# A change to a kernel

A Trainium2 kernel in Tile. Each change is traced through the code before it is run; then its result is given, and at the end why.

## The inputs

From the reference program:

~~~python
D_MODEL = 2048
BATCH = 1
SEQ = 256
DEPTH = 2
N_A = DEPTH // 2
N_B = DEPTH - N_A
POOL_WINDOWS = (2, 4, 8, 16)
N_POOL_GROUPS = len(POOL_WINDOWS)
POOL_GROUP = D_MODEL // N_POOL_GROUPS
N_DIFF_HEADS = D_MODEL // 256
DIFF_HEAD_DIM = D_MODEL // N_DIFF_HEADS // 2
V_HEAD_DIM = 2 * DIFF_HEAD_DIM
ROT_DIM = DIFF_HEAD_DIM // 4
ROPE_THETA = 500000.0
Q_BLOCK = 128
D_FF = -(-8 * D_MODEL // (3 * 256)) * 256
EPS = 1e-6
kernel_name = "yoco_pool_diffattn_hybrid"
_drawn_inputs = setup_inputs
def setup_inputs(seed: int = 0) -> dict:
    key = jax.random.key(seed)
    ks = jax.random.split(key, 20)
    f32 = jnp.float32
    D = D_MODEL
    def gain(k, shape):
        return 1.0 + 0.05 * jax.random.normal(k, shape, f32)
    return {
        "x": jax.random.normal(ks[0], (BATCH, SEQ, D), f32),
        "norm_mix_pre": gain(ks[1], (DEPTH, D)),
        "norm_mix_post": gain(ks[2], (DEPTH, D)),
        "norm_ffn_pre": gain(ks[3], (DEPTH, D)),
        "norm_ffn_post": gain(ks[4], (DEPTH, D)),
        "w_pool": jax.random.normal(ks[5], (N_A, N_POOL_GROUPS, POOL_GROUP, POOL_GROUP), f32) * POOL_GROUP ** -0.5,
        "pool_scale": 1.0 + 0.1 * jax.random.normal(ks[6], (N_A, D), f32),
        "kv_norm": gain(ks[7], (D,)),
        "w_kv": jax.random.normal(ks[8], (D, 2 * D), f32) * D ** -0.5,
        "w_q": jax.random.normal(ks[9], (N_B, D, D), f32) * D ** -0.5,
        "lambda_q1": 0.1 * jax.random.normal(ks[10], (N_B, DIFF_HEAD_DIM), f32),
        "lambda_k1": 0.1 * jax.random.normal(ks[11], (N_B, DIFF_HEAD_DIM), f32),
        "lambda_q2": 0.1 * jax.random.normal(ks[12], (N_B, DIFF_HEAD_DIM), f32),
        "lambda_k2": 0.1 * jax.random.normal(ks[13], (N_B, DIFF_HEAD_DIM), f32),
        "subln_gain": gain(ks[14], (N_B, V_HEAD_DIM)),
        "w_o": jax.random.normal(ks[15], (N_B, D, D), f32) * D ** -0.5,
        "w_ffn_gate": jax.random.normal(ks[16], (DEPTH, D, D_FF), f32) * D ** -0.5,
        "w_ffn_up": jax.random.normal(ks[17], (DEPTH, D, D_FF), f32) * D ** -0.5,
        "w_ffn_down": jax.random.normal(ks[18], (DEPTH, D_FF, D), f32) * D_FF ** -0.5,
    }
def setup_inputs(seed=0):
    import zlib
    import numpy as np
    out = dict(_drawn_inputs(seed))
    spreads = {}
    factors = {}
    for name, (base, spread) in spreads.items():
        noise = np.random.default_rng([zlib.crc32(name.encode()), seed]).standard_normal(out[name].shape)
        drawn = base * np.exp(spread * noise) if base else spread * noise
        out[name] = __import__('jax').numpy.asarray(drawn.astype(out[name].dtype))
    for name, factor in factors.items():
        out[name] = (out[name] * factor).astype(out[name].dtype)
    return out
~~~

## The kernel

This version passes the check below.

~~~python
import math
from contextlib import ExitStack
import numpy as np
import concourse.bass as bass
import concourse.tile as tile
from concourse import mybir
from concourse.masks import make_identity
from concourse._compat import with_exitstack
F32 = mybir.dt.float32
F32R = mybir.dt.float32r
I32 = mybir.dt.int32
AF = mybir.ActivationFunctionType
ALU = mybir.AluOpType
AX = mybir.AxisListType
PSUM = bass.MemoryType.PSUM
P = 128
D = 2048
S = 256
NT = D // P
DFF = 5632
FT = DFF // P
NH = 8
HD = 128
VD = 256
ROT = 32
CB = 512
KC = 2
AHEAD = 3
WINDOWS = (2, 4, 8, 16)
EPS = 1e-6
SPAN = 144
LAMBDA_INIT = 0.8 - 0.6 * math.exp(-0.3 * 1)
SCALE = HD ** -0.5
MASKED = -1e30
LAM = 5 * NT + 2
NCOL = LAM + 4
RSQRT_SEED = float(0x5F3759DF)
@with_exitstack
def yoco_kernel(ctx: ExitStack, tc: tile.TileContext, ins, out):
    nc = tc.nc
    const = ctx.enter_context(tc.tile_pool(name="const", bufs=1))
    hlp = ctx.enter_context(tc.tile_pool(name="hlp", bufs=70))
    wp = ctx.enter_context(tc.tile_pool(name="wp", bufs=3))
    tmp = ctx.enter_context(tc.tile_pool(name="tmp", bufs=2))
    tiny = ctx.enter_context(tc.tile_pool(name="tiny", bufs=2))
    psm = ctx.enter_context(tc.tile_pool(name="psm", bufs=6, space=PSUM))
    pss = ctx.enter_context(tc.tile_pool(name="pss", bufs=2, space=PSUM))
    count = [0]
    def uid(s):
        count[0] += 1
        return f"{s}_{count[0]}"
    def slot(dtype=F32):
        return hlp.tile([P, 512], dtype, tag="hl", name=uid("hl"))
    def bank():
        return psm.tile([P, 512], F32, tag="mm", name=uid("mm"))
    def side():
        return pss.tile([P, 512], F32, tag="ms", name=uid("ms"))
    def half(tag="h", bufs=8):
        return tmp.tile([P, 256], F32, tag=tag, name=uid(tag), bufs=bufs)
    def small(n, tag, dtype=F32, bufs=2):
        return tiny.tile([P, n], dtype, tag=tag, name=uid(tag), bufs=bufs)
    xrow = [[slot() for _ in range(4)] for _ in range(2)]
    x_in = ins["x"][0]
    for c in range(4):
        for tb in range(2):
            nc.sync.dma_start(xrow[tb][c], x_in[tb * P:(tb + 1) * P, c * CB:(c + 1) * CB])
    band = []
    for i in range(2):
        band.append(slot()[:, :2 * (SPAN + 16)].rearrange("p (g u) -> p g u", g=2))
        nc.sync.dma_start(band[i], ins["band"][:, 2 * i:2 * i + 2, :])
    cols = const.tile([P, NCOL], F32, name="cols")
    nc.gpsimd.dma_start(cols, ins["cols"])
    ident = const.tile([P, P], F32, name="ident")
    make_identity(nc, ident)
    ones = const.tile([P, P], F32, name="ones")
    nc.gpsimd.memset(ones, 1.0)
    eps = const.tile([P, 1], F32, name="eps")
    nc.vector.memset(eps, EPS)
    mask = const.tile([P, 2 * P], F32, name="mask")
    nc.gpsimd.memset(mask, 0.0)
    nc.gpsimd.affine_select(
        out=mask[:, P:], in_=mask[:, P:], compare_op=ALU.is_ge, fill=MASKED,
        base=0, pattern=[[-1, P]], channel_multiplier=1,
    )
    specs = []
    def add_block(w, rows, c0):
        for r in range(0, rows, KC * P):
            specs.append(w[r:r + KC * P, c0:c0 + CB].rearrange("(kt p) n -> p kt n", p=P))
    for g in range(4):
        add_block(ins["w_pool"][0, g], CB, 0)
    def add_ffn(l):
        for b in range(DFF // CB):
            add_block(ins["w_ffn_gate"][l], D, b * CB)
            add_block(ins["w_ffn_up"][l], D, b * CB)
        for b in range(4):
            add_block(ins["w_ffn_down"][l], DFF, b * CB)
    add_ffn(0)
    for b in range(4):
        add_block(ins["w_kv"], D, b * CB)
    for b in range(4):
        add_block(ins["w_q"][0], D, b * CB)
    for b in range(4):
        add_block(ins["w_kv"], D, D + b * CB)
    for b in range(4):
        add_block(ins["w_o"][0], D, b * CB)
    add_ffn(1)
    ready = []
    loaded = []
    def load_weights(upto):
        while len(loaded) < min(upto, len(specs)):
            raw = wp.tile([P, KC, CB], F32, tag="wr", name=uid("wr"), bufs=4)
            nc.sync.dma_start(raw, specs[len(loaded)])
            loaded.append(raw)
    gate = [None, None]
    def behind(i, ins):
        if gate[i] is not None:
            tc.add_manual_dep(
                ins.ins, gate[i].ins.name,
                mybir.DependencyInfo(mybir.DependencyClass.NoSync, mybir.DependencyReason.DATA), reason="queue")
    def stage_weights(upto):
        while len(ready) < min(upto, len(specs)):
            i = len(ready)
            load_weights(i + 1)
            src = loaded[i]
            loaded[i] = None
            wh = wp.tile([P, KC, CB], F32R, tag="wh", name=uid("wh"), bufs=AHEAD + 1)
            wl = wp.tile([P, KC, CB], F32R, tag="wl", name=uid("wl"), bufs=AHEAD + 1)
            behind(0, nc.scalar.copy(wh, src))
            behind(1, nc.vector.tensor_tensor(out=wl, in0=src, in1=wh.bitcast(F32), op=ALU.subtract))
            ready.append((wh, wl))
            load_weights(i + 3)
    used = [0]
    def take_weights():
        i = used[0]
        used[0] += 1
        got = ready[i]
        ready[i] = None
        return got
    def next_weights():
        stage_weights(used[0] + 1 + AHEAD)
        return take_weights()
    later = []
    def run_later(n=1):
        for _ in range(min(n, len(later))):
            later.pop(0)()
    def block_t(xs, feed=None):
        ps = [bank() for _ in range(4)]
        last = len(xs) - 1
        for k0 in range(0, len(xs), KC):
            if feed is not None:
                feed(k0)
            wh, wl = next_weights()
            for n in range(4):
                cols = slice(n * P, (n + 1) * P)
                for j in range(KC):
                    k = k0 + j
                    nc.tensor.matmul(ps[n], wh[:, j, cols], xs[k], start=(k == 0), stop=False)
                    nc.tensor.matmul(ps[n][:, S:], wl[:, j, cols], xs[k][:, :S], start=False, stop=(k == last))
            run_later()
        return ps
    def block_r(xs, done, feed=None, tail=0):
        ps = [bank() for _ in range(2)]
        end = len(xs) - 1
        def product(tb, k0, w):
            hi = slice(tb * P, (tb + 1) * P)
            lo = slice(S + tb * P, S + (tb + 1) * P)
            for j in range(KC):
                k = k0 + j
                nc.tensor.matmul(ps[tb], xs[k][:, hi], w[0][:, j, :], start=(k == 0), stop=False)
                nc.tensor.matmul(ps[tb], xs[k][:, hi], w[1][:, j, :], start=False, stop=False)
                nc.tensor.matmul(ps[tb], xs[k][:, lo], w[0][:, j, :], start=False, stop=(k == end))
        tail *= KC
        for k0 in range(0, len(xs) - tail, KC):
            if feed is not None:
                feed(k0)
            w = next_weights()
            for tb in range(2):
                product(tb, k0, w)
            run_later()
        if tail:
            k1 = len(xs) - tail
            ws = []
            stage_weights(used[0] + AHEAD + 1)
            for k0 in range(k1, len(xs), KC):
                if feed is not None:
                    feed(k0)
                ws.append(take_weights())
                product(0, k0, ws[-1])
            done(0, ps[0])
            for i, w in enumerate(ws):
                product(1, k1 + i * KC, w)
            done(1, ps[1])
        else:
            for tb in range(2):
                done(tb, ps[tb])
    def collect(ps, dst):
        s = half()
        nc.scalar.copy(s, ps[:, S:])
        nc.vector.tensor_tensor(out=dst, in0=ps[:, :S], in1=s, op=ALU.add)
    def split(dst, src, gain):
        hi, lo = dst[:, :S], dst[:, S:]
        if gain is None:
            i0 = nc.scalar.copy(hi, src)
            i1 = nc.vector.tensor_tensor(out=lo, in0=src, in1=hi.bitcast(F32), op=ALU.subtract)
        else:
            i0 = nc.scalar.mul(hi, src, gain)
            i1 = nc.vector.scalar_tensor_tensor(
                out=lo, in0=src, scalar=gain, in1=hi.bitcast(F32), op0=ALU.mult, op1=ALU.subtract)
        return i0, i1
    def rsqrt(src, scale, base=None, first=False):
        n = src.shape[1]
        a = small(n, "rs_a")
        if base is None:
            nc.vector.tensor_scalar(out=a, in0=src, scalar1=scale, scalar2=EPS, op0=ALU.mult, op1=ALU.add)
        else:
            nc.vector.scalar_tensor_tensor(out=a, in0=src, scalar=scale, in1=base, op0=ALU.mult, op1=ALU.add)
        sd = small(n, "rs_sd")
        i0 = nc.scalar.activation(sd, src, AF.Sqrt, bias=eps if base is None else base, scale=scale)
        y = small(n, "rs_y")
        nc.vector.reciprocal(y, sd)
        y2 = small(n, "rs_y2")
        nc.vector.tensor_tensor(out=y2, in0=y, in1=y, op=ALU.mult)
        u = small(n, "rs_u")
        nc.vector.scalar_tensor_tensor(out=u, in0=y2, scalar=-0.5, in1=a, op0=ALU.mult, op1=ALU.mult)
        r = small(n, "rs_r", bufs=8)
        i1 = nc.vector.scalar_tensor_tensor(out=r, in0=u, scalar=1.5, in1=y, op0=ALU.add, op1=ALU.mult)
        if first:
            gate[:] = [i0, i1]
        return r
    def spread(r):
        dg = half()
        for tb in range(2):
            nc.vector.tensor_scalar(
                out=dg[:, tb * P:(tb + 1) * P], in0=ident, scalar1=r[tb], scalar2=None, op0=ALU.mult)
        ps = side()
        nc.tensor.matmul(ps[:, :S], ones, dg, start=True, stop=True)
        return ps[:, :S]
    def gain_at(c0):
        return lambda k: cols[:, c0 + k:c0 + k + 1]
    mix_pre = [gain_at(0), gain_at(NT)]
    ffn_pre = [gain_at(2 * NT), gain_at(3 * NT)]
    kv_gain = gain_at(4 * NT)
    lam_p = small(2, "lam_p")
    for i in range(2):
        nc.vector.tensor_tensor(
            out=lam_p[:, i:i + 1], in0=cols[:, LAM + 2 * i:LAM + 2 * i + 1],
            in1=cols[:, LAM + 2 * i + 1:LAM + 2 * i + 2], op=ALU.mult)
    ps = side()
    nc.tensor.matmul(ps[:, 0:2], ones, lam_p, start=True, stop=True)
    lam_e = small(2, "lam_e")
    nc.scalar.activation(lam_e, ps[:, 0:2], AF.Exp)
    neg_lam = const.tile([P, 1], F32, name="neg_lam")
    nc.vector.tensor_tensor(out=neg_lam, in0=lam_e[:, 1:2], in1=lam_e[:, 0:1], op=ALU.subtract)
    nc.vector.tensor_scalar(out=neg_lam, in0=neg_lam, scalar1=-LAMBDA_INIT, scalar2=None, op0=ALU.add)
    nc.scalar.activation(small(2, "warm"), lam_e, AF.Sqrt)
    subln = const.tile([P, 2], F32, name="subln")
    nc.vector.tensor_scalar(out=subln, in0=cols[:, 5 * NT:5 * NT + 2], scalar1=1.0 - LAMBDA_INIT, scalar2=None, op0=ALU.mult)
    def on_rows(v):
        rows = [slot() for _ in range(4)]
        def load(c):
            nc.sync.dma_start(rows[c], v[c * CB:(c + 1) * CB].partition_broadcast(P))
        return rows, [lambda c=c: load(c) for c in range(4)]
    def mean_rsqrt(ss, first=False):
        ms = small(1, "ms")
        nc.vector.tensor_reduce(out=ms, in_=ss, axis=AX.X, op=ALU.add)
        return rsqrt(ms, 1.0 / D, None, first)
    def square(src, total):
        nc.scalar.activation(slot(), src, AF.Square, accum_out=total)
    def sums():
        return [small(4, "ss", bufs=4) for _ in range(2)]
    ss = sums()
    for c in range(4):
        square(xrow[0][c], ss[0][:, c:c + 1])
        nc.vector.scalar_tensor_tensor(
            out=slot(), in0=xrow[1][c], scalar=1.0, in1=xrow[1][c], op0=ALU.mult, op1=ALU.mult,
            accum_out=ss[1][:, c:c + 1])
    r = [mean_rsqrt(ss[tb], True) for tb in range(2)]
    bs0, bs1 = [], []
    for i in range(2):
        b0 = slot()[:, :2 * SPAN].rearrange("p (g u) -> p g u", g=2)
        b1 = slot()[:, :2 * P].rearrange("p (g u) -> p g u", g=2)
        nc.vector.tensor_scalar(
            out=b0[:, :, :16], in0=band[i][:, :, SPAN:], scalar1=r[0], scalar2=None, op0=ALU.mult)
        nc.vector.tensor_scalar(
            out=b0[:, :, 16:], in0=band[i][:, :, 16:SPAN], scalar1=r[0], scalar2=None, op0=ALU.mult)
        i1 = nc.vector.tensor_scalar(
            out=b1, in0=band[i][:, :, :P], scalar1=r[1], scalar2=None, op0=ALU.mult)
        if i == 0:
            gate[1] = i1
        bs0 += [b0[:, 0, :], b0[:, 1, :]]
        bs1 += [b1[:, 0, :], b1[:, 1, :]]
    stage_weights(1)
    scale_rows, loads = on_rows(ins["pool_scale"][0])
    post_rows, more = on_rows(ins["norm_mix_post"][0])
    xs = [slot(F32R) for _ in range(NT)]
    def windows(k):
        g = k // 4
        ps = side()
        sl = slice((k % 4) * P, (k % 4 + 1) * P)
        nc.tensor.matmul(
            ps[:, :SPAN], xrow[0][g][:, sl], bs0[g], start=True, stop=False, skip_group_check=True)
        nc.tensor.matmul(
            ps[:, P:S], xrow[1][g][:, sl], bs1[g], start=False, stop=True, skip_group_check=True)
        ins = split(xs[k], ps[:, :S], mix_pre[0](k))
        if k == 1:
            gate[:] = ins
    def add(m, r, tb, c, sl=slice(0, CB)):
        return nc.vector.scalar_tensor_tensor(
            out=xrow[tb][c][:, sl], in0=m[tb][c][:, sl], scalar=r[tb],
            in1=xrow[tb][c][:, sl], op0=ALU.mult, op1=ALU.add)
    def residual(m, r, rest, gain, keep=None):
        xs = [slot(F32R) for _ in range(NT)]
        done = [0, 0]
        def turn(i):
            ps = side()
            for j in range(2):
                k = 2 * i + j
                for tb in range(2):
                    nc.tensor.transpose(
                        out=ps[:, j * S + tb * P:j * S + (tb + 1) * P],
                        in_=xrow[tb][k // 4][:, (k % 4) * P:(k % 4 + 1) * P], identity=ident)
            for j in range(2):
                ins = split(xs[2 * i + j], ps[:, j * S:(j + 1) * S], gain(2 * i + j))
            if i == 0:
                gate[:] = ins
            if keep is not None:
                nc.vector.tensor_copy(keep[i], ps)
        def feed(k0):
            while done[1] < min(NT // 2, k0 // 2 + 2):
                i = done[1]
                while done[0] < min(NT // 2, i + 3 if i else 1):
                    j = done[0]
                    for tb in range(2):
                        piece = slice(j % 2 * 256, (j % 2 + 1) * 256)
                        if tb == 1:
                            add(m, r, tb, j // 2, piece)
                        elif j >= 2:
                            behind(1, add(m, r, tb, j // 2, piece))
                    done[0] += 1
                turn(i)
                while rest:
                    behind(1, rest.pop(0)())
                done[1] += 1
        ss2 = sums()
        r_row = half("r_row", 1)
        r_col = []
        def squares(c):
            for tb in range(2):
                square(xrow[tb][c], ss2[tb][:, c:c + 1])
        later[:0] = [lambda: None] + [lambda c=c: squares(c) for c in range(4)] + [
            lambda: r_col.extend(mean_rsqrt(ss2[tb]) for tb in range(2)),
            lambda: nc.scalar.copy(r_row, spread(r_col)),
        ]
        return xs, feed, r_row, r_col
    def project(blocks, gain_rows, scale_rows=None, feed=None, tail=2, ready=None):
        m = [[slot() for _ in range(4)] for _ in range(2)]
        ss = sums()
        r = [None, None]
        base = [None, None]
        rest = []
        def finish(c, tb, ps):
            src = ps
            if scale_rows is not None:
                src = m[tb][c]
                nc.vector.tensor_tensor(out=src, in0=ps, in1=scale_rows[c], op=ALU.mult)
            square(src, ss[tb][:, c:c + 1])
            if c == 2:
                base[tb] = small(1, "base")
                nc.vector.tensor_reduce(out=base[tb], in_=ss[tb][:, :3], axis=AX.X, op=ALU.add)
                nc.vector.tensor_scalar(
                    out=base[tb], in0=base[tb], scalar1=1.0 / D, scalar2=EPS, op0=ALU.mult, op1=ALU.add)
                nc.scalar.activation(small(1, "warm"), base[tb], AF.Sqrt)
            if c == 3:
                r[tb] = rsqrt(ss[tb][:, 3:], 1.0 / D, base[tb], True)
                rest.append(lambda: nc.vector.tensor_tensor(out=m[tb][c], in0=src, in1=gain_rows[c], op=ALU.mult))
                if ready is not None:
                    ready(tb, m, r, rest)
                elif tb == 0:
                    add(m, r, 0, 0)
            else:
                nc.vector.tensor_tensor(out=m[tb][c], in0=src, in1=gain_rows[c], op=ALU.mult)
        for c in range(4):
            block_r(blocks[c], lambda tb, ps: finish(c, tb, ps), feed and (lambda k0: feed(c, k0)),
                    tail if c == 3 else 0)
        return m, r, rest
    fed = [0]
    def feed_windows(g, k0):
        if k0 == 0:
            loads[g]()
            more[g]()
        while fed[0] < min(NT, 4 * g + k0 + 4):
            windows(fed[0])
            fed[0] += 1
    m, r, rest = project([xs[4 * g:4 * g + 4] for g in range(4)], post_rows, scale_rows, feed_windows)
    def hidden(xs, feed, r_row):
        hs = []
        for b in range(DFF // CB):
            ps = block_t(xs, feed if b == 0 else None)
            gates = []
            for n in range(4):
                gates.append(half("gr", 5))
                collect(ps[n], gates[n])
            for t in gates:
                nc.vector.tensor_tensor(out=t, in0=t, in1=r_row, op=ALU.mult)
                s = half()
                nc.scalar.activation(s, t, AF.Sigmoid)
                nc.vector.tensor_tensor(out=t, in0=t, in1=r_row, op=ALU.mult)
                nc.vector.tensor_tensor(out=t, in0=t, in1=s, op=ALU.mult)
            ps = block_t(xs)
            up = []
            for n in range(4):
                up.append(half())
                collect(ps[n], up[n])
            for n in range(4):
                nc.vector.tensor_tensor(out=up[n], in0=up[n], in1=gates[n], op=ALU.mult)
                h = slot(F32R)
                split(h, up[n], None)
                hs.append(h)
        return hs
    xs, feed, r_row, _ = residual(m, r, rest, ffn_pre[0])
    hs = hidden(xs, feed, r_row)
    post_rows, later[:0] = on_rows(ins["norm_ffn_post"][0])
    m, r, rest = project([hs] * 4, post_rows)
    xt = [slot() for _ in range(NT // 2)]
    xs, feed, r_row, r_col = residual(m, r, rest, kv_gain, xt)
    xq = [slot(F32R) for _ in range(NT)]
    for k in range(NT):
        later.append(lambda k=k: split(xq[k], xt[k // 2][:, (k % 2) * S:(k % 2 + 1) * S], mix_pre[1](k)))
    rope_c, rope_s = slot()[:ROT], slot()[:ROT]
    nc.scalar.dma_start(rope_c, ins["rope_c"].rearrange("p a b -> p (a b)"))
    nc.scalar.dma_start(rope_s, ins["rope_s"].rearrange("p a b -> p (a b)"))
    def heads(ps):
        pair = slot()
        for j in range(2):
            t = half()
            collect(ps[j], t)
            nc.vector.tensor_tensor(out=pair[:, j * S:(j + 1) * S], in0=t, in1=r_row, op=ALU.mult)
        top = pair[:ROT, :]
        sw = slot()[:ROT]
        nc.vector.stream_shuffle(sw, top, mask=[(i + ROT // 2) % ROT for i in range(ROT)])
        nc.vector.tensor_tensor(out=sw, in0=sw, in1=rope_s, op=ALU.mult)
        nc.vector.tensor_tensor(out=top, in0=top, in1=rope_c, op=ALU.mult)
        nc.vector.tensor_tensor(out=top, in0=top, in1=sw, op=ALU.add)
        return pair
    keys = []
    for b in range(4):
        ps = block_t(xs, feed if b == 0 else None)
        for i in range(2):
            keys.append(heads(ps[2 * i:2 * i + 2]))
    attn = [None] * NH
    def softmax(h, q):
        k = keys[h]
        at = []
        for qb in range(2):
            nk = (qb + 1) * P
            sc_ps = side()
            for j in range(2):
                nc.tensor.matmul(
                    sc_ps[:, j * nk:(j + 1) * nk], q[:, j * S + qb * P:j * S + (qb + 1) * P],
                    k[:, j * S:j * S + nk], start=True, stop=True)
            sc = slot()
            sc3 = sc[:, :2 * nk].rearrange("p (j k) -> p j k", j=2)
            nc.vector.scalar_tensor_tensor(
                out=sc3, in0=sc_ps[:, :2 * nk].rearrange("p (j k) -> p j k", j=2), scalar=SCALE,
                in1=mask[:, 2 * P - nk:].unsqueeze(1).to_broadcast([P, 2, nk]), op0=ALU.mult, op1=ALU.add)
            top = small(2, "sm_max")
            nc.vector.tensor_reduce(out=top, in_=sc3, axis=AX.X, op=ALU.max, negate=True)
            tot = small(2, "sm_sum")
            for j in range(2):
                nc.scalar.activation(
                    sc3[:, j, :], sc3[:, j, :], AF.Exp, bias=top[:, j:j + 1], accum_out=tot[:, j:j + 1])
            rec = small(2, "sm_rec")
            nc.vector.reciprocal(rec, tot)
            nc.vector.tensor_tensor(out=rec[:, 1:2], in0=rec[:, 1:2], in1=neg_lam, op=ALU.mult)
            a = half()
            nc.vector.tensor_scalar(
                out=a[:, :nk], in0=sc3[:, 0, :], scalar1=rec[:, 0:1], scalar2=None, op0=ALU.mult)
            nc.vector.scalar_tensor_tensor(
                out=a[:, :nk], in0=sc3[:, 1, :], scalar=rec[:, 1:2], in1=a[:, :nk], op0=ALU.mult, op1=ALU.add)
            at.append(a)
        attn[h] = at
    a_t = [None] * NH
    def turn(h):
        at = attn[h]
        ps = side()
        for i, (qb, kb) in enumerate(((0, 0), (1, 0), (1, 1))):
            nc.tensor.transpose(
                out=ps[:, i * P:(i + 1) * P], in_=at[qb][:, kb * P:(kb + 1) * P], identity=ident)
        a_t[h] = slot()
        nc.scalar.copy(a_t[h][:, :3 * P], ps[:, :3 * P])
    for b in range(4):
        ps = block_t(xq)
        for i in range(2):
            h = 2 * b + i
            q = heads(ps[2 * i:2 * i + 2])
            later.append(lambda h=h, q=q: softmax(h, q))
        later.append(lambda: None)
        for i in range(2):
            later.append(lambda h=2 * b + i: turn(h))
    xo = [slot(F32R) for _ in range(NT)]
    o_row = [None] * NH
    def values(h, v):
        hc = slice((h % 2) * VD, (h % 2 + 1) * VD)
        a = a_t[h]
        ps = side()
        nc.tensor.matmul(ps[:, :VD], a[:, 0:P], v[0][:, hc], start=True, stop=True)
        nc.tensor.matmul(ps[:, VD:], a[:, P:2 * P], v[0][:, hc], start=True, stop=False)
        nc.tensor.matmul(ps[:, VD:], a[:, 2 * P:3 * P], v[1][:, hc], start=False, stop=True)
        so = small(2, "o_ss")
        for qb in range(2):
            j = half()
            nc.scalar.activation(j, ps[:, qb * VD:(qb + 1) * VD], AF.Square, accum_out=so[:, qb:qb + 1])
        r = rsqrt(so, 1.0 / VD)
        o = o_row[h] = slot()
        for qb in range(2):
            nc.scalar.mul(o[:, qb * VD:(qb + 1) * VD], ps[:, qb * VD:(qb + 1) * VD], r[:, qb:qb + 1])
    def outputs(h):
        o = o_row[h]
        ps = side()
        for vb in range(2):
            for qb in range(2):
                nc.tensor.transpose(
                    out=ps[:, vb * S + qb * P:vb * S + (qb + 1) * P],
                    in_=o[:, qb * VD + vb * P:qb * VD + (vb + 1) * P], identity=ident)
        for vb in range(2):
            split(xo[2 * h + vb], ps[:, vb * S:(vb + 1) * S], subln[:, vb:vb + 1])
    post_rows, loads = on_rows(ins["norm_mix_post"][1])
    later.extend(loads)
    for b in range(4):
        v = [slot() for _ in range(2)]
        block_r(xs, lambda tb, ps: nc.scalar.mul(v[tb], ps, r_col[tb]))
        for i in range(2):
            later.append(lambda h=2 * b + i, v=v: values(h, v))
        later.append(lambda: None)
        for i in range(2):
            later.append(lambda h=2 * b + i: outputs(h))
    m, r, rest = project([xo] * 4, post_rows)
    xs, feed, r_row, _ = residual(m, r, rest, ffn_pre[1])
    hs = hidden(xs, feed, r_row)
    def store(tb, m, r, rest):
        for c in range(4):
            if c == 3:
                rest.pop()()
            add(m, r, tb, c)
            nc.sync.dma_start(out[0, tb * P:(tb + 1) * P, c * CB:(c + 1) * CB], xrow[tb][c])
    post_rows, later[:0] = on_rows(ins["norm_ffn_post"][1])
    project([hs] * 4, post_rows, tail=AHEAD + 1, ready=store)
_ROWS = ["norm_mix_post", "norm_ffn_post", "pool_scale"]
_COLS = [
    "norm_mix_pre", "norm_ffn_pre", "kv_norm", "subln_gain", "lambda_q1", "lambda_k1", "lambda_q2", "lambda_k2",
]
_WEIGHTS = ["w_pool", "w_kv", "w_q", "w_o", "w_ffn_gate", "w_ffn_up", "w_ffn_down"]
def _tables():
    t = np.arange(P)[:, None]
    u = np.arange(SPAN)[None, :]
    band = np.zeros((P, 4, SPAN), np.float32)
    band0 = np.zeros((P, 4, 16), np.float32)
    for g, w in enumerate(WINDOWS):
        inside = (u >= t) & (u < t + w)
        one = (u == t).astype(np.float32)
        band[:, g] = inside / np.float32(w) - one
        n = np.minimum(u + 1, w).astype(np.float32)
        band0[:, g] = (inside / n - one)[:, :16]
    half = ROT // 2
    inv = np.float32(500000.0) ** (-np.arange(0, ROT, 2, dtype=np.float32) / np.float32(ROT))
    ang = np.arange(S, dtype=np.float32)[:, None] * inv[None, :].astype(np.float32)
    c, s = np.cos(ang).T.astype(np.float32), np.sin(ang).T.astype(np.float32)
    rope_c = np.concatenate([c, c], 0)
    rope_s = np.concatenate([-s, s], 0)
    assert rope_c.shape == (2 * half, S)
    return {
        "band": np.concatenate([band, band0], axis=2),
        "rope_c": np.stack([rope_c, rope_c], 1),
        "rope_s": np.stack([rope_s, rope_s], 1),
    }
def kernel(**inputs):
    import concourse.bacc as bacc
    from concourse.bass_utils import run_bass_kernel_spmd
    nc = bacc.Bacc("TRN2", target_bir_lowering=False, num_devices=1)
    arrays, aps = {}, {}
    given = {n: inputs[n] for n in ["x"] + _ROWS + _WEIGHTS}
    given["cols"] = np.concatenate([np.asarray(inputs[n]).reshape(-1, P) for n in _COLS]).T
    for name, a in {**given, **_tables()}.items():
        a = np.ascontiguousarray(a)
        arrays[f"in_{name}"] = a
        aps[name] = nc.dram_tensor(f"in_{name}", a.shape, mybir.dt.from_np(a.dtype), kind="ExternalInput").ap()
    out = nc.dram_tensor("out_0", (1, S, D), F32, kind="ExternalOutput").ap()
    with tile.TileContext(nc) as tc:
        yoco_kernel(tc, aps, out)
    r = run_bass_kernel_spmd(nc, [arrays], core_ids=[0])
    return r.results[0]["out_0"]
~~~

## The check

Each version is built for the chip and then run in the instruction-level simulator with its race detector on. The run must end, and the outputs must be finite and agree with the reference within bounds. A version can fail by a data race, a semaphore race, a deadlock, NaN or inf, wrong values, a read of memory that it has not written, or a refusal by the build. The simulator fills memory that was never written with NaN and refuses most reads of bytes that still belong to an earlier tile. Tile gives a tile its slot at its first write; tiles of one tag take their slots in the order in which the code first writes them, while other ready work may be reordered; a deadlock over slots is found when the kernel is built. The race detector takes semaphore waits and drains, with what follows from them, as order. Queue order serves between TensorE's matmuls and transposes, except in the row-tile case below; on another engine it does not order a compute instruction's write after an earlier compute instruction's read, whatever the distance. It also counts as data races, when nothing orders them, two engines on one PSUM bank and 32-partition quadrant, reads included; two matmuls from different row tiles of one tiling mode into one bank and quadrant; and two Pool instructions in which different Q7 cores both read or both write the same 16 partitions, the cores being counted from each operand's start partition. A wait on an engine's compute instruction covers its earlier compute instructions. Most reads of SBUF or PSUM bytes last written under another tensor's name are refused, padding included.

## Change 1, to the kernel above

~~~diff
--- before.py
+++ after.py
@@ -25,7 +25,7 @@
 ROT = 32
 CB = 512
 KC = 2
-AHEAD = 3
+AHEAD = 4
 WINDOWS = (2, 4, 8, 16)
 EPS = 1e-6
 SPAN = 144
@@ -39,7 +39,7 @@
 def yoco_kernel(ctx: ExitStack, tc: tile.TileContext, ins, out):
     nc = tc.nc
     const = ctx.enter_context(tc.tile_pool(name="const", bufs=1))
-    hlp = ctx.enter_context(tc.tile_pool(name="hlp", bufs=70))
+    hlp = ctx.enter_context(tc.tile_pool(name="hlp", bufs=68))
     wp = ctx.enter_context(tc.tile_pool(name="wp", bufs=3))
     tmp = ctx.enter_context(tc.tile_pool(name="tmp", bufs=2))
     tiny = ctx.enter_context(tc.tile_pool(name="tiny", bufs=2))
@@ -55,7 +55,7 @@
         return psm.tile([P, 512], F32, tag="mm", name=uid("mm"))
     def side():
         return pss.tile([P, 512], F32, tag="ms", name=uid("ms"))
-    def half(tag="h", bufs=8):
+    def half(tag="h", bufs=7):
         return tmp.tile([P, 256], F32, tag=tag, name=uid(tag), bufs=bufs)
     def small(n, tag, dtype=F32, bufs=2):
         return tiny.tile([P, n], dtype, tag=tag, name=uid(tag), bufs=bufs)
@@ -140,6 +140,8 @@
         stage_weights(used[0] + 1 + AHEAD)
         return take_weights()
     later = []
+    def nothing():
+        pass
     def run_later(n=1):
         for _ in range(min(n, len(later))):
             later.pop(0)()
@@ -310,7 +312,7 @@
             in1=xrow[tb][c][:, sl], op0=ALU.mult, op1=ALU.add)
     def residual(m, r, rest, gain, keep=None):
         xs = [slot(F32R) for _ in range(NT)]
-        done = [0, 0]
+        done = [0]
         def turn(i):
             ps = side()
             for j in range(2):
@@ -326,28 +328,27 @@
             if keep is not None:
                 nc.vector.tensor_copy(keep[i], ps)
         def feed(k0):
-            while done[1] < min(NT // 2, k0 // 2 + 2):
-                i = done[1]
-                while done[0] < min(NT // 2, i + 3 if i else 1):
-                    j = done[0]
-                    for tb in range(2):
-                        piece = slice(j % 2 * 256, (j % 2 + 1) * 256)
-                        if tb == 1:
-                            add(m, r, tb, j // 2, piece)
-                        elif j >= 2:
-                            behind(1, add(m, r, tb, j // 2, piece))
-                    done[0] += 1
+            while done[0] < min(NT // 2, k0 // 2 + 2):
+                i = done[0]
+                if i == 0:
+                    add(m, r, 1, 0, slice(0, 256))
+                elif i == 1:
+                    add(m, r, 1, 0, slice(256, 512))
+                if i in (1, 3, 5):
+                    c = (i + 1) // 2
+                    behind(1, add(m, r, 0, c))
+                    add(m, r, 1, c)
                 turn(i)
-                while rest:
+                if i in (1, 2):
                     behind(1, rest.pop(0)())
-                done[1] += 1
+                done[0] += 1
         ss2 = sums()
         r_row = half("r_row", 1)
         r_col = []
         def squares(c):
             for tb in range(2):
                 square(xrow[tb][c], ss2[tb][:, c:c + 1])
-        later[:0] = [lambda: None] + [lambda c=c: squares(c) for c in range(4)] + [
+        later[:0] = [nothing, nothing] + [f for c in range(4) for f in (lambda c=c: squares(c), nothing)] + [
             lambda: r_col.extend(mean_rsqrt(ss2[tb]) for tb in range(2)),
             lambda: nc.scalar.copy(r_row, spread(r_col)),
         ]
@@ -494,7 +495,7 @@
             h = 2 * b + i
             q = heads(ps[2 * i:2 * i + 2])
             later.append(lambda h=h, q=q: softmax(h, q))
-        later.append(lambda: None)
+        later.append(nothing)
         for i in range(2):
             later.append(lambda h=2 * b + i: turn(h))
     xo = [slot(F32R) for _ in range(NT)]
@@ -531,7 +532,7 @@
         block_r(xs, lambda tb, ps: nc.scalar.mul(v[tb], ps, r_col[tb]))
         for i in range(2):
             later.append(lambda h=2 * b + i, v=v: values(h, v))
-        later.append(lambda: None)
+        later.append(nothing)
         for i in range(2):
             later.append(lambda h=2 * b + i: outputs(h))
     m, r, rest = project([xo] * 4, post_rows)
~~~

### Trace

1. The diff, hunk by hunk.
- `AHEAD` 3→4: tags "wh" and "wl" get 5 slots each, staging runs one chunk deeper, and the last `project` has `tail=5`.
- `hlp` 70→68: tag "hl".
- `half` default 8→7: tag "h".
- `nothing()`: a named empty callable.
- `done = [0]`: one counter.
- `feed` rewritten: whole-block adds into `xrow[tb][c]` at i=1,3,5; `rest` is popped at i=1 and i=2.
- `later[:0]` grows from 7 to 12 entries, which moves `squares`, `r_col` and the `r_row` write.
- Two `lambda: None` become `nothing`; same effect.

2. SBUF. "wh" and "wl" tiles are 2×512×4 = 4096 B, so +8192 B. "hl" gives back 2×2048 B and "h" 1024 B. Net +3072 B.
The sum in bytes: hl 68×2048 = 139264; wr 4×4096 = 16384; wh and wl 10×4096 = 40960; h 7168; gr 5120; r_row 1024. Subtotal 209920.
`const`: cols 86×4 = 344, ident 512, ones 512, mask 1024, three small tiles at up to 32 B. About 2500.
`tiny`: rs_r 8 slots, ss 4, and 16 other tags at 2 slots, 44 slots; at 32 B padding 1408. Total about 213800 B.
The Trainium skill, page "SBUF — State Buffer", gives 224 KiB active less 16 KiB of descriptor scratch, about 208 KiB = 212992 B. The passing version comes to about 210750 B. The new total is over by about 800 B if the scratch is exactly 16 KiB and the padding is as assumed. With no padding at all, `tiny` is roughly 350 B and `const` 2408 B: 212680 B, some 300 B under. The allocator's lines are not printed, so this suspicion stays open. A refusal for space is possible, not certain.

3. New `feed`: does every add precede its transpose? `turn(i)` reads k=2i and 2i+1, that is block i//2, half i%2.
- i=0: `add(m, r, 1, 0, slice(0, 256))`; tb=0 block 0 was added in `finish` by `add(m, r, 0, 0)`. Covered.
- i=1: second half of (1,0), then c=1 for both tb.
- i=3 adds c=2, first needed at turn 4. i=5 adds c=3, first needed at turn 6.
Each region is added once. `m[tb][3]` is written by the two `rest` entries, popped after turn 1 and turn 2, both before i=5. `rest` has exactly two entries, so no pop hits an empty list. The banks those entries read are two of six "mm" slots and `block_t` takes the other four, as the count 2+4=6 allows.

4. `behind(1, ...)` edges. `gate[1]` is set in turn 0 to the last split's VectorE instruction, which depends on the adds of block 0 only. The gated adds (c≥1) and `rest` do not feed it, so no cycle forms.

5. Timing of `squares`. `block_t` has 16/2 = 8 trips, each running `feed(k0)` then `run_later()`. Trip t completes turns up to t+1: trip 0 does i=0,1; trip 2 does i=3; trip 4 does i=5. The list is [nothing, nothing, sq0, nothing, sq1, nothing, sq2, nothing, sq3, nothing, r_col, r_row]. sq0 runs at trip 2, sq1 at trip 4 (added at trip 0), sq2 at trip 6 (added at trip 2). Those follow their adds.

6. Is `r_row` written before its first read? Eight trips pop entries 0 to 7. Entry 8 is sq3, entry 10 is `r_col.extend(...)`, entry 11 is `nc.scalar.copy(r_row, spread(r_col))`. In `hidden`, b=0:
`ps = block_t(xs, feed if b == 0 else None)`, then `collect`, then `nc.vector.tensor_tensor(out=t, in0=t, in1=r_row, op=ALU.mult)`.
No `run_later` stands between the block and that line. The old list had 1+4+2 = 7 entries, so the copy came at trip 6 of the first block. Now it is traced in trip 3 of the second `block_t(xs)`, the up projection, after eight reads of `r_row` (two for each of four gates). Dependencies come from access history in trace order, so those reads have no producer; the later copy is ordered after them as a write after read. In the first `residual`, `r_row = half("r_row", 1)` is the first tile of its tag and nothing else writes it. The gates of b=0 read a tile with no write behind it. This holds on every schedule. Whether Tile rejects a read of a tile that has no slot yet, or lets the simulator meet it, is not in the printed lines, and the Trainium skill does not say.

7. The second `residual` has the same shape: `heads(ps[...])` for b=0 multiplies by `r_row` after only eight pops. With one slot in the tag, the bytes there belong to the first `r_row` tile. The third repeats it in `hidden`. `r_col` is filled long before the value blocks use it.

8. Shift of the `later` queue in attention. Second residual: 12+16 = 28 entries against 32 key trips, so all `xq` splits are traced before `block_t(xq)`. The query and value sections start with an empty queue and are unchanged in count. After `hidden`, `on_rows` loads go in front of an empty queue.

9. Weight slots. `next_weights` stages up to used+5, so five chunks are live against five slots. The final tail: 22 chunks, `tail=5`; `stage_weights(used[0] + AHEAD + 1)` stages exactly the five held chunks, which fit. With `tail=2` the two held chunks and three more also fit. In the pool projection, c=3 has `len(xs)-tail` = 0 and both chunks are in the tail, which the same call stages.

10. "hl" peak in the down projection: hs 44, xrow 8, m 8, post rows 4 give 64, plus `square` scratch: under 68. In attention: xrow 8, xs 16, xq 16, xt 8 draining, keys 8, rope 2, about 60 with temporaries. At the end of `hidden`: xs 16 + xrow 8 + 40 earlier hs = 64, and the last four h tiles come after `xs` is finished. This closes narrowly. Tag "h": four `up` plus one collect scratch is 5; softmax holds four `a` tiles until `turn`, which runs in the same following block, before the two-plus-two tiles of `heads`. Seven slots suffice.

11. Weighing. The read of `r_row` before any write (step 6) is certain on every schedule and is met in layer 0, first gate block; it is a read of unwritten memory, with NaN as its consequence if the read is let through. A refusal at build, for space (step 2) or for the writerless tile, would come earlier but rests on unprinted allocator behaviour. The expected first failure is the unwritten read of `r_row`.

Verdict before the run: it reads memory that it has not written, or goes out of bounds (chance of passing: 2 in 100).

### Result

The version was refused by the build.

~~~text
ValueError: Not enough space for pool "tiny" with 1.25 kb per partition, max_allocated=0 in MemoryType.SB. There was 0.40625 kb per partition left
  Pool allocated at kernel.py:45
  line 590, in kernel: yoco_kernel(tc, aps, out)
~~~

## Trying a fix

Step 2 left open the overrun now reported: pool "tiny" wants 1.25 kb, 0.40625 kb remains, so 864 B are missing; one "hl" slot returns 2048. Step 6 also found `r_row` read after eight pops although its copy is entry 11; eight entries mend that.

~~~diff
--- before.py
+++ after.py
@@ -40,5 +40,5 @@
     nc = tc.nc
     const = ctx.enter_context(tc.tile_pool(name="const", bufs=1))
-    hlp = ctx.enter_context(tc.tile_pool(name="hlp", bufs=68))
+    hlp = ctx.enter_context(tc.tile_pool(name="hlp", bufs=67))
     wp = ctx.enter_context(tc.tile_pool(name="wp", bufs=3))
     tmp = ctx.enter_context(tc.tile_pool(name="tmp", bufs=2))
@@ -349,5 +349,5 @@
             for tb in range(2):
                 square(xrow[tb][c], ss2[tb][:, c:c + 1])
-        later[:0] = [nothing, nothing] + [f for c in range(4) for f in (lambda c=c: squares(c), nothing)] + [
+        later[:0] = [nothing, nothing] + [lambda c=c: squares(c) for c in range(4)] + [
             lambda: r_col.extend(mean_rsqrt(ss2[tb]) for tb in range(2)),
             lambda: nc.scalar.copy(r_row, spread(r_col)),
~~~

Freeing 2048 B covers the missing 864 B. The eight entries end with the `r_row` copy in trip 7, before the first `collect`; block 3 is added in trip 4 and squared in trip 5. The new risk is 67 "hl" slots: the down projection needs about 66, and the last four tiles of `hidden` follow the release of `xs`. A hidden slot deadlock or a fault in the new adds remains possible but unlikely. Chance of passing: 85 in 100.

The patched version passed the check.

The run confirms that both hunks together build and pass; on a chip the patched version was not run. It cures the refusal, and the queue order that step 6 objected to is mended in the same patch, so neither hunk was tested alone. It gives up one more "hl" slot and the `nothing` entries between the `squares` calls. `bufs=6` in `half` would by arithmetic also cover the shortage.

## Why change 1 failed

All SBUF pools that are open at the same time, as all of this kernel's are, must together fit in one partition's budget, counted with padded slots. `bufs=AHEAD + 1` on "wh" and "wl" spends 8192 B more while `bufs=68` and `bufs=7` return 5120 B. With `AHEAD = 3` the kernel kept 2208 B free.

Tile takes dependencies in trace order, so a read traced before its writer has no producer. The old seven entries fitted the first block's eight pops. No run reached that second fault.

On a chip. The build refuses this version, so no program exists and nothing reaches a chip.

The trace in hindsight. Step 2 reached the cause and let it go: "The allocator's lines are not printed, so this suspicion stays open." Its padded sum was already over 212992 B. It was set against an unpadded sum, "some 300 B under", which assumed that slots of 4 to 16 B are packed tightly. Tile pads SBUF slots to 32 B per partition, so only the padded sum applied.

The count was also off. "16 other tags at 2 slots, 44 slots" should be 14 tags: the `small(...)` calls give 28 + 8 + 4 = 40 slots, not 44. The padded total is 213696 B, still 704 B over 208 KiB. The message gives a shortage of 864 B, 160 B more: either the space that the build had was that much smaller, or 160 B were taken by something that the count leaves out. The printed lines do not show which, so a sum just under 208 KiB does not prove that the pools fit.

Step 11 admitted that a refusal "would come earlier", yet ranked step 6 first. The order traced in step 6 holds in the code, but the build stopped before it could be run; the patched version mends it. Step 8 has a slip that does not bear on the result: the value section does not "start with an empty queue", because the two `softmax` entries, `nothing` and the two `turn` entries of the last query block are still in `later`, as they are in the original kernel.

To carry over. When a change trades slots between SBUF pools in a kernel already near 208 KiB per partition, add up every tag of the pools that are open at the same time, with each slot rounded up to 32 B. If that sum is over the limit, the refusal for space comes before any fault that needs a run.
